# A change to a kernel

A Trainium2 kernel in raw Bass. Each change is traced through the code before it is run; then its result is given, and at the end why.

## The inputs

From the reference program:

~~~python
D_MODEL = 1024
BATCH = 1
SEQ = 512
DEPTH = 2
GRID_W = 64
CTX_LEN = 256
CHUNK = 64
EPS = 1e-6
N_MOD = 6
HY_WIDTH = D_MODEL // 4
HY_ORDER = 2
HY_SHORT = 3
HY_EMB = 33
HY_HIDDEN = 64
HY_FAST_DECAY = 0.3
HY_SLOW_DECAY = 1.5
HY_TARGET = 1e-2
GDN_HEADS = D_MODEL // 256
GDN_DK = 128
GDN_DV = 128
GDN_SHORT = 3
RET_HEADS = D_MODEL // 256
RET_DK = 64
RET_DV = 64
ROPE_BASE = 10000.0
MIX_WIDTH = HY_WIDTH + GDN_HEADS * GDN_DV + RET_HEADS * RET_DV
FFN_HIDDEN = ((8 * D_MODEL + 3 * 256 - 1) // (3 * 256)) * 256
IN_SIZES = (
    3 * HY_WIDTH,
    2 * GDN_HEADS * GDN_DK + GDN_HEADS * GDN_DV,
    GDN_HEADS * GDN_DV,
    2 * GDN_HEADS,
    2 * GDN_HEADS,
    RET_HEADS * RET_DK,
    RET_HEADS * RET_DK,
    RET_HEADS * RET_DV,
    RET_HEADS * RET_DV,
)
IN_WIDTH = sum(IN_SIZES)
kernel_name = 'hybrid_hyena_gdn_retention_dit'
~~~

The reference program's inputs, by name, type and shape:

~~~text
x: float32 [1, 512, 1024]
c: float32 [1, 1024]
ctx: float32 [1, 256, 1024]
c_ctx: float32 [1024]
mod_w: float32 [2, 1024, 6144]
mod_b: float32 [2, 6144]
norm1_g: float32 [2, 1024]
w_in: float32 [2, 1024, 3856]
hy_conv_w: float32 [2, 3, 768]
hy_conv_b: float32 [2, 768]
hy_f_w1: float32 [2, 33, 64]
hy_f_b1: float32 [2, 64]
hy_f_freq1: float32 [2, 64]
hy_f_w2: float32 [2, 64, 64]
hy_f_b2: float32 [2, 64]
hy_f_freq2: float32 [2, 64]
hy_f_w3: float32 [2, 64, 1024]
hy_bias: float32 [2, 2, 256]
gdn_conv_w: float32 [2, 3, 1536]
gdn_a_log: float32 [2, 2, 4]
gdn_dt_bias: float32 [2, 2, 4]
gdn_norm_g: float32 [2, 128]
ret_decay_logit: float32 [2, 2, 4]
w_out: float32 [2, 1024, 1024]
norm2_g: float32 [2, 1024]
ffn_w_in: float32 [2, 1024, 5632]
ffn_w_out: float32 [2, 2816, 1024]
final_norm_g: float32 [1024]
~~~

## The kernel

This version passes the check below. Parts that the changes do not touch are left out, as marked.

~~~python
import math
from contextlib import ExitStack
import numpy as np
import concourse.bass as bass
from concourse import mybir
F32 = mybir.dt.float32
BF16 = mybir.dt.bfloat16
F32R = mybir.dt.float32r
ALU = mybir.AluOpType
ACT = mybir.ActivationFunctionType
P = 128
D = 1024
DC = D // P
CTX = 256
LAT = 512
TOK = CTX + LAT
DEPTH = 2
FF = 2816
FC = FF // P
HYW = 256
HEADS = 4
# ... lines 22 to 24 left out
SEG = {"ctx": (0, CTX), "lat": (CTX, LAT)}
BLK = 2048
RING = 3
HY_COL, QKV_COL, Z_COL, AB_COL = 0, 768, 2304, 2816
RQ_COL, RK_COL, RV_COL, RG_COL = 2832, 3088, 3344, 3600
N_MODB, N_OUTB, N_FIB, N_FOB = 24, 4, FC, 2 * DC
IN_BLOCKS = [HY_COL, HY_COL + 256, HY_COL + 512, RQ_COL, RK_COL, RV_COL, RG_COL] \
    + [QKV_COL + 256 * i for i in range(6)] + [Z_COL, Z_COL + 256]
N_INB = len(IN_BLOCKS)
MODB, N1G, N2G, FNG = 0, 48, 56, 64
HCW, HCB, GCW, GNG = 72, 90, 96, 132
ALOG, DTB, RLOG, EPSC, EPSQ = 136, 144, 152, 160, 161
NPAR = 164
# ... lines 38 to 44 stand in the diff
PI_IN = 3.1415925
WORK = 22528
W_TAB, W_K, W_CONV, W_RAW, W_TOK = 0, 8192, 14336, 17408, 19724
W_RQK, W_RV, W_RC, W_ROPE, W_D, W_DT, W_P = 0, 3072, 4608, 8576, 9600, 12672, 14208
W_RM = 17280
W_QKV, W_G, W_GRAW, W_GSQ = 0, 9216, 9216, 9216 + 3 * 772
# ... lines 51 to 55 left out
    def did(self, key=None):
        self.n += 1
        if key is not None:
            self.values[(self.name, key)] = self.n
        return self.sem, 1
    def at(self, *key):
        return self.sem, self.values.get((self.name, key[0] if len(key) == 1 else key), 1)
def backbone(nc, values, tokens, cond, weights, w_ab, layer_params, filter_params, mats, level_masks,
             tab_lat, tab_ctx, win_lat, win_ctx, zpos, ret_tab, rope_tab, out):
    with ExitStack() as stack:
        def sb(name, shape, dt=F32):
            return stack.enter_context(nc.sbuf_tensor(name, shape, dt))
        def semaphore(name):
            return stack.enter_context(nc.semaphore(name))
        xT = sb("xT", [P, DC, TOK])
        ring = sb("ring", [P, RING, BLK])
        tmp_at = nc.sbuf_base
        tmp = sb("tmp", [P, 4, 512])
        area = nc.sbuf_base
        hT = sb("hT", [P, DC, TOK])
        mix = sb("mix", [P, DC, TOK])
        work = sb("work", [P, WORK])
        def over(name, shape, at):
            return nc.alloc_sbuf_tensor_at(name, shape, F32R, offset=area + 4 * at)
        hid = [over("hid_hi", [P, FC, LAT], DC * 2 * LAT), over("hid_lo", [P, FC, LAT], DC * 2 * LAT + FC * LAT)]
        hmod = [over("hmod_hi", [P, DC, LAT], 0), over("hmod_lo", [P, DC, LAT], DC * LAT)]
# ... lines 82 to 88 stand in the diff
                    nc.alloc_sbuf_tensor_at("in_lo", [P, 2, DC * P], F32R, offset=tmp_at)]
        mat = sb("mat", [P, 8, P])
        lev = sb("lev", [P, 2, P + 64 * (NLEV - 1)], BF16)
        par = sb("par", [P, NPAR])
        wab = sb("wab", [P, DC * 16])
# ... lines 94 to 98 left out
        rstd = sb("rstd", [P, TOK])
        gs = sb("gs", [P, 10, CHUNKS, 8])
        lam = sb("lam", [P, 4, 8])
# ... lines 102 to 107 stand in the diff
            v = work[:, at:at + n]
            if len(shape) == 2:
                return v.rearrange("p (a b) -> p a b", b=shape[1])
            if len(shape) == 3:
                return v.rearrange("p (a b c) -> p a b c", b=shape[1], c=shape[2])
            return v
        ident = mat[:, IDENT, :]
        ones = mat[:, ONES, :]
        eps = par[:, EPSC:EPSC + 1]
        epsq = par[:, EPSQ:EPSQ + 1]
        landed = [semaphore(f"weights_landed_{i}") for i in range(RING)]
# ... lines 119 to 126 left out
        S = {(e, p): Steps(semaphore(f"{e}_{p}_steps"), f"{e}_{p}", values) for e in engines for p in PARTS}
# ... lines 128 to 136 left out
        def stages():
            for l in range(DEPTH):
# ... lines 139 to 151 left out
                yield "out", l
                for seg in (("lat", "ctx") if l == 0 else ("lat",)):
                    yield "norm2_" + seg, l
                    yield "ffn_in_" + seg, l
# ... lines 156 to 163 stand in the diff
        N_LAYER = N_MODB + N_INB + N_OUTB + N_FIB + N_FOB
        OFFSET = {"mod": 0, "in": N_MODB, "out": N_MODB + N_INB, "fi": N_MODB + N_INB + N_OUTB,
                  "fo": N_MODB + N_INB + N_OUTB + N_FIB}
        STREAM, POSITION = [], {}
        for l_ in range(DEPTH):
# ... lines 169 to 172 left out
            for s_ in (("lat", "ctx") if l_ == 0 else ("lat",)):
                for part, count in (("fi", N_FIB), ("fo", N_FOB)):
                    for i in range(count):
                        POSITION[l_, part + "_" + s_, i] = len(STREAM)
# ... lines 177 to 188 stand in the diff
        OF_ROWS = {POSITION[l_, "fo_" + s_, i] for l_ in range(DEPTH)
                   for s_ in (("lat", "ctx") if l_ == 0 else ("lat",)) for i in range(N_FOB)}
        def piece(q):
# ... lines 192 to 198 stand in the diff
                raw = ring[:, n % RING, P * k0:P * k1].rearrange("p (k c) -> p k c", c=P)
            else:
                k0, k1 = 0, DC
                raw = ring[:, n % RING, :].rearrange("p (k c) -> p k c", k=DC)[:, :, P * m:P * m + P]
            parts = [w[:, q % 2, 0:P * (k1 - k0)].rearrange("p (k c) -> p k c", c=P)
                     for w in (in_parts if n in OF_IN else wpart)]
            return n, k0, k1 - k0, raw, parts
        def wait_block(eng, n):
            eng.wait_ge(landed[n % RING], 16 * (n // RING + 1))
        def segs(l, both=False):
            return ["lat", "ctx"] if (l == 0 or both) else ["lat"]
# ... lines 210 to 251 left out
        def units_of(l, c):
            at = sum(len(segs(l, both=(k >= 4))) for k in range(c))
            return list(enumerate(segs(l, both=(c >= 4)), at))
        def squares():
# ... lines 256 to 265 stand in the diff
            return 1 - n if n < 2 else CHUNKS + 1 - n
        def need_o(l, n):
            return l < DEPTH - 1 or n >= 2
        def flat(v):
            return v.rearrange("p h c -> p (h c)")
        def group(d):
# ... lines 272 to 276 left out
            for i, k in enumerate(("S", "Sgl")):
                o = 3072 + (2 * d + i) * 512
                g[k] = hTf[:, o:o + 512].rearrange("p (h c) -> p h c", c=P)
            return g
# ... lines 281 to 288 stand in the diff
            return v.unsqueeze(2).broadcast_to([P, HEADS, P])
        def all_heads(m):
            return m.unsqueeze(1).broadcast_to([P, HEADS, P])
# ... lines 292 to 295 left out
        block = stack.enter_context(nc.Block())
        @block.sync
        def _(sp):
# ... lines 299 to 301 left out
            for n, at in enumerate(STREAM):
                if n == 2 * RING:
                    sp.dma_start(xT[:, :, :], tokens).then_inc(tokens_in, 16)
                if n >= RING:
                    if (n - RING, 1) in PIECE:
                        sp.wait_ge(*S["vector", "proj"].at("lo", PIECE[n - RING, 1]))
                    else:
                        sp.wait_ge(*S["tensor", "proj"].at("block", n - RING))
                sp.dma_start(ring[:, n % RING, :], weights[at, :, :]).then_inc(landed[n % RING], 16)
            sp.wait_ge(*S["vector", "proj"].at("final", 7))
            sp.dma_start(out, hT[:, :, CTX:TOK]).then_inc(stored, 16)
            sp.wait_ge(stored, 16)
        @block.tensor
        def _(pe):
            T = S["tensor", "proj"]
            V = S["vector", "proj"]
            A = S["scalar", "proj"]
            def mod(l):
# ... lines 320 to 329 left out
                for b in range(N_MODB):
# ... lines 331 to 333 left out
                    for m in range(2):
                        q = PIECE[n, m]
                        k0, kc, parts = piece(q)[1], piece(q)[2], piece(q)[4]
# ... lines 337 to 343 left out
                        mm.then_inc(*T.did(("piece", q)))
# ... lines 345 to 352 left out
            def norm(name, l, sgs):
                for s in sgs:
                    t0, w = SEG[s]
                    for k in range(DC):
                        pe.wait_ge(*A.at(name, l, s, "sq", k))
                        sq = norm_area(name, s)[:, k, :]
# ... lines 359 to 375 stand in the diff
                    wait_block(pe, n)
                    for m in range(2):
                        ss = sgs_of(item)
                        for s in ss:
                            free = evac(item - 3, s) if item >= 3 and s in sgs_of(item - 3) else None
# ... lines 381 to 388 stand in the diff
                        lambda i, s: A.at("hy", l, i, s))
            def ret_proj(l):
                both = lambda i: segs(l, both=(i in (2, 3)))
                columns("ret", l, "in", (3, 4), both, hT, lambda i, s: A.at("ret", l, i, s))
# ... lines 393 to 406 left out
                for m in range(2):
                    for s in segs(l):
                        item = 4 + m
                        free = A.at("ret", l, item - 3, s) if s in both(item - 3) else None
                        product("ret", l, item, m, n, s, hT, DC, free)
                T.values[(T.name, ("block", n))] = T.n
            def gdn_proj(l):
                def between(i):
                    if i == 1:
                        gate_sums(l)
                    if 3 <= i < 11:
                        head_norm(l, i - 3)
                both = lambda i: segs(l, both=(4 <= i < 12))
                for item in range(16):
                    q = PIECE[block_no(l, "in", 7 + item // 2), item % 2]
                    pe.wait_ge(*V.at("lo", q))
# ... lines 423 to 432 left out
            def split_product(q, out_, src, k_at, start=True, stop=True, made=None):
                n, k0, kc, raw, parts = piece(q)
                for i, (a, b) in enumerate(((1, 0), (0, 1), (0, 0))):
                    for k in range(kc):
                        if made is not None and i < 2:
                            pe.wait_ge(*made[b](k))
                        mm = pe.matmul(out_, parts[a][:, k, :], src(b, k_at + k), start=(start and i == 0 and k == 0),
                                       stop=(stop and i == 2 and k == kc - 1))
                return mm
            def out_proj(l):
                for item in range(DC):
                    q = PIECE[block_no(l, "out", item // 2), item % 2]
                    pe.wait_ge(*V.at("lo", q))
                    for s in segs(l):
# ... lines 447 to 449 left out
                        split_product(q, ps[:, item % 3 + (0 if s == "lat" else 3), 0:w],
                                      lambda b, k: mixp[b][:, k, t0:t0 + w], 0,
                                      made=(lambda k: A.at("mix_hi", l, k), lambda k: V.at("mix_lo", l, k))
# ... lines 453 to 455 left out
            def ffn_in(l, s):
                w = SEG[s][1]
                for item in range(2 * FC):
                    q = PIECE[block_no(l, "fi_" + s, item // 2), item % 2]
                    pe.wait_ge(*V.at("lo", q))
                    if item >= 6:
                        pe.wait_ge(*(V if item % 2 else A).at("fi", l, s, item - 6))
                    split_product(q, ps[:, item % 6, 0:w], lambda b, k: hmod[b][:, k, 0:w], 0,
                                  made=(lambda k: A.at("h_hi", l, s, k), lambda k: V.at("h_lo", l, s, k))
                                  if item == 0 else None)\
                        .then_inc(*T.did(("fi", l, s, item)))
                    T.values[(T.name, ("piece", q))] = T.n
            def ffn_out(l, s):
                w = SEG[s][1]
                for item in range(DC):
                    for part in range(4):
                        q = PIECE[block_no(l, "fo_" + s, 2 * item + part // 2), part % 2]
# ... lines 473 to 480 stand in the diff
            def filters(l, s):
# ... lines 482 to 496 left out
                for t in range(nt):
# ... lines 498 to 503 left out
                    yield
                tab = tables(s)
                sd = sum_diff(s)
                pe.wait_ge(tables_in, tables_count(("mod" if s == "lat" else "filter_ctx"), l))
# ... lines 508 to 520 stand in the diff
                tab = tables(s)
                conv = wk(W_CONV, 4, TOK)
                tok = wk(W_TOK, 4, 512)
                yf = wk(W_RAW, 4, 512)
# ... lines 525 to 564 left out
            def retention(l):
                rqk = wk(W_RQK, 4, TOK)
                rv = wk(W_RV, CHUNKS, 256)
                pr = wk(W_P, 6, 512)
                pe.wait_ge(tables_in, tables_count("ret_proj", l))
                for c in range(4):
# ... lines 571 to 580 stand in the diff
                for s, h, chunks in ret_work(l):
                    t0, w = SEG[s]
# ... lines 583 to 603 left out
                for s in segs(l):
                    w = SEG[s][1]
                    for p in range(2):
                        oc, cc, sq, rs = ret_out(s, p)
# ... lines 608 to 611 left out
                    for p in range(2):
                        oc, cc, sq, rs = ret_out(s, p)
# ... lines 614 to 617 left out
            TG, VG, AG, GG = (S[e, "gdn"] for e in engines)
            def gate_sums(l):
# ... lines 620 to 627 left out
                mm.then_inc(*TG.did((l, "gc")))
            def head_norm(l, c):
                for u, s in units_of(l, c):
# ... lines 631 to 633 left out
                    if u >= 2:
                        pe.wait_ge(*AG.at(l, "sqrt", u - 2))
# ... lines 636 to 644 stand in the diff
                G = [group(d) for d in range(2)]
                def bank(d, i):
                    return ps[:, 4 * d + i, :]
                def turned(out_, src):
# ... lines 649 to 651 left out
                def decay(n, d):
# ... lines 653 to 657 left out
                    four(bank(d, 0), lambda h: G[d]["Ag"][:, h, :], lambda h: mat[:, GT if d == 0 else LT, :])\
                        .then_inc(*TG.did((l, n, d, "dec")))
                def gram(n, d):
                    cs = slice(P * chunk_of(n, d), P * chunk_of(n, d) + P)
                    pe.wait_ge(*AG.at(l, n, d, "dec"))
                    four(bank(d, 0), lambda h: qkv[:, 4 + h, cs], lambda h: qkv[:, 4 + h, cs])\
                        .then_inc(*TG.did((l, n, d, "G")))
                def scores(n, d):
                    cs = slice(P * chunk_of(n, d), P * chunk_of(n, d) + P)
                    pe.wait_ge(*VG.at(l, n, d, "L"))
                    if need_o(l, n):
                        four(bank(d, 0), lambda h: qkv[:, h, cs], lambda h: qkv[:, 4 + h, cs])\
                            .then_inc(*TG.did((l, n, d, "A")))
                def v_turned(n, d):
                    cs = slice(P * chunk_of(n, d), P * chunk_of(n, d) + P)
                    pe.wait_ge(*AG.at(l, n, d, "k"))
                    turned(bank(d, 0), lambda h: qkv[:, 8 + h, cs]).then_inc(*TG.did((l, n, d, "v")))
# ... lines 675 to 691 left out
                for n in range(CHUNKS + 1):
# ... lines 693 to 736 left out
                    for d in range(2):
# ... lines 738 to 740 left out
                        turned(bank(d, 0), lambda h: qkv[:, 4 + h, cs]).then_inc(*TG.did((l, n, d, "k")))
# ... lines 742 to 744 left out
                    between = {1: (v_turned, 0), 2: (gates, 0), 3: (attn_turned, 0), 4: (decay, 1), 5: (gram, 1), 6: (scores, 1)}
                    for i in range(1, NLEV):
                        part, ahead = between.get(i, (None, 0))
                        for d in range(2):
# ... lines 749 to 754 left out
                            mm.then_inc(*TG.did((l, n, d, "P", i)))
                        if part and n + ahead < CHUNKS:
                            part(n + ahead, 0)
                        for d in range(2):
# ... lines 759 to 766 left out
                            mm.then_inc(*TG.did((l, n, d, "XP", i)))
                        if part and n + ahead < CHUNKS:
                            part(n + ahead, 1)
# ... lines 770 to 785 stand in the diff
                elif stage == "norm1":
                    norm("norm1", l, ["lat", "ctx"])
                elif stage == "filter_ctx":
                    for _ in filters(l, "ctx"):
# ... lines 790 to 816 left out
        def _(act):
            T, V, A, G = (S[e, "proj"] for e in engines)
            TH, VH, AH, GH = (S[e, "hyena"] for e in engines)
            TR, VR, AR, GR = (S[e, "ret"] for e in engines)
            TG, VG, AG, GG = (S[e, "gdn"] for e in engines)
# ... lines 822 to 878 left out
            def gdn_proj(l):
                qkv = wk(W_QKV, 12, TOK)
                act.wait_ge(*G.at("halo", l, "gd"))
                def silu(i):
                    act.wait_ge(*V.at("gd", l, i, "conv"))
                    ss = segs(l, both=(i >= 4))
                    lo = min(SEG[s][0] for s in ss)
                    act.activation(qkv[:, i, lo:TOK], qkv[:, i, lo:TOK], ACT.Silu).then_inc(*AG.did(("gds", l, i)))
                q0 = PIECE[block_no(l, "in", 7), 0]
                split_hi(q0)
                for k in range(DC):
                    act.activation(hpart[0][:, k, :], hT[:, k, :], ACT.Copy).then_inc(*A.did(("hT_hi", l, k)))
# ... lines 891 to 914 left out
                        silu(11)
# ... lines 916 to 927 stand in the diff
            def out_proj(l):
                q0 = PIECE[block_no(l, "out", 0), 0]
                split_hi(q0)
# ... lines 931 to 940 left out
            def ffn_in(l, s):
# ... lines 942 to 948 stand in the diff
                        if i >= 2:
                            act.wait_ge(*V.at("fi", l, s, item - 3))
                        act.activation(tmp[:, i % 2, 0:w], ps[:, item % 6, 0:w], ACT.Silu)\
                            .then_inc(*A.did(("fi", l, s, item)))
                    else:
                        act.wait_ge(*V.at("fi", l, s, item))
                        act.activation(hid[0][:, i, 0:w], tmp[:, 2 + i % 2, 0:w], ACT.Copy)\
# ... lines 956 to 972 stand in the diff
                    act.activation(modrow[:, b % 2, :], ps[0:4, b % 2, 0:256], ACT.Copy)\
                        .then_inc(*A.did(("modrow", l, b)))
                    if b in FILTERS_ACT:
# ... lines 976 to 978 left out
            def filters(l, s):
# ... lines 980 to 983 left out
                for i in range(2):
                    act.wait_ge(*VH.at(l, s, "arg", i))
                    act.activation(hb, arg, ACT.Sin).then_inc(*AH.did((l, s, "sin", i)))
                    yield
                K = spectrum()
                for j in range(nt):
# ... lines 990 to 1001 stand in the diff
                for t in range(nt):
# ... lines 1003 to 1009 left out
            def retention(l):
                rc = work[:, W_RC:W_RC + 3968]
                act.wait_ge(tables_in, tables_count("ret_proj", l))
                for h in range(HEADS):
                    dt, tmp = decay_of(h)
# ... lines 1015 to 1022 left out
                for s in segs(l):
                    w = SEG[s][1]
                    for p in range(2):
                        oc, cc, sq, rs = ret_out(s, p)
                        last = list(ret_work(l))[-1]
# ... lines 1028 to 1065 left out
            def head_roots(l, c):
                for u, s in units_of(l, c):
# ... lines 1068 to 1071 left out
                    act.activation(roots()[:, u % 2, 0:w], ps[:, 6 + u % 2, 0:w], ACT.Sqrt,
                                   bias=epsq if c < 4 else eps, scale=float(P) if c < 4 else 1.0)\
                        .then_inc(*AG.did((l, "sqrt", u)))
            def gdn(l):
                G_ = [group(d) for d in range(2)]
                def moved(to, n, d, b, step, key, func=ACT.Copy, scale=1.0):
                    act.wait_ge(*TG.at(l, n, d, *step))
# ... lines 1079 to 1082 left out
                for n in range(CHUNKS + 1):
# ... lines 1084 to 1095 left out
                    for i in range(NLEV):
# ... lines 1097 to 1103 left out
                            if i == 4 and n + 1 < CHUNKS:
                                moved("dec", n + 1, d, 0, ("dec",), ("dec",), ACT.Exp)
# ... lines 1106 to 1128 stand in the diff
                        act.wait_ge(start_in, 48)
                        act.activation(condT[:, :, :], condT[:, :, :], ACT.Silu).then_inc(*A.did("silu_c"))
                        act.activation(cond_parts[:, 4 * DC:4 * DC + P], ones, ACT.Copy).then_inc(*A.did())
# ... lines 1132 to 1165 left out
        def _(dve):
            T, V, A, G = (S[e, "proj"] for e in engines)
            TH, VH, AH, GH = (S[e, "hyena"] for e in engines)
            TR, VR, AR, GR = (S[e, "ret"] for e in engines)
            TG, VG, AG, GG = (S[e, "gdn"] for e in engines)
            def step(ins, steps, key=None):
                ins.then_inc(*steps.did(key))
                dve.wait_ge(steps.sem, steps.n)
            def mod(l):
# ... lines 1175 to 1178 left out
                filt = filters(l, "lat")
                for b in range(N_MODB):
# ... lines 1181 to 1187 stand in the diff
                dve.wait_ge(*T.at("turned", l, N_MODB - 1))
                rows_of = ps[:, 7, 0:192].rearrange("p (c r e) -> p c r e", r=2, e=2)
# ... lines 1190 to 1233 left out
            def hy_proj(l):
# ... lines 1235 to 1253 left out
                    dve.wait_ge(*T.at("rv", l, c))
                    dve.tensor_copy(rv[:, c, :], ps[:, 6 + c % 2, 0:256]).then_inc(*V.did(("rv", l, c)))
# ... lines 1256 to 1261 stand in the diff
                step(dve.tensor_copy(gs[:, 5, :, :], ab[:, :, 8:16]), VG, (l, "ab"))
            def gates_a(l):
# ... lines 1264 to 1281 left out
            def head_scale(l, c):
                for u, s in units_of(l, c):
                    w = SEG[s][1]
                    dve.wait_ge(*AG.at(l, "sqrt", u))
                    rs = roots()[:, u % 2, 0:w]
                    dve.reciprocal(rs, rs).then_inc(*VG.did((l, "nrec", u)))
            def gdn_proj(l):
                qkv = wk(W_QKV, 12, TOK)
                q0 = PIECE[block_no(l, "in", 7), 0]
# ... lines 1291 to 1313 left out
            def split_lo(q):
                n, k0, kc, raw, parts = piece(q)
                dve.wait_ge(*A.at("hi", q))
                dve.tensor_tensor(parts[1], raw, parts[0].bitcast(F32), ALU.subtract).then_inc(*V.did(("lo", q)))
            def out_proj(l):
                q0 = PIECE[block_no(l, "out", 0), 0]
                split_lo(q0)
                for k in range(DC):
                    lo = 0 if l == 0 else CTX
# ... lines 1323 to 1332 left out
            def ffn_in(l, s):
# ... lines 1334 to 1341 stand in the diff
                        dve.wait_ge(*T.at("fi", l, s, item))
                        dve.wait_ge(*A.at("fi", l, s, item - 1))
                        step(dve.tensor_tensor(h, ps[:, item % 6, 0:w], tmp[:, i % 2, 0:w], ALU.mult), V,
                             ("fi", l, s, item))
                        dve.wait_ge(*A.at("hid_hi", l, s, i))
                        dve.tensor_tensor(hid[1][:, i, 0:w], h, hid[0][:, i, 0:w].bitcast(F32), ALU.subtract)\
# ... lines 1348 to 1354 stand in the diff
                            split_lo(q0 + 4 * i + part + 1)
                    dve.wait_ge(*T.at("fo", l, s, i, 3))
                    residual(("fo", l, s, i), i, s, 40, i % 6)
            def filters(l, s):
# ... lines 1359 to 1378 left out
                dve.wait_ge(tables_in, tables_count(("mod" if s == "lat" else "filter_ctx"), l))
# ... lines 1380 to 1483 left out
            def gdn(l):
# ... lines 1485 to 1511 left out
                        dve.tensor_copy(g["S"], bank(d, 3)).then_inc(*VG.did((l, n, d, "S")))
                    else:
                        dve.wait_ge(*GG.at(l, n, d, "Sgl"))
                        dve.tensor_tensor(g["S"], g["Sgl"], bank(d, 3), ALU.add).then_inc(*VG.did((l, n, d, "S")))
# ... lines 1516 to 1529 left out
                for n in range(CHUNKS):
# ... lines 1531 to 1546 left out
                    for i in range(1, NLEV):
                        for d in range(2):
                            g = G_[d]
                            dve.wait_ge(*TG.at(l, n, d, "P", i))
                            mask = lev[:, d, P + 64 * (i - 1):P + 64 * i].rearrange("p (n b) -> p n b", b=1 << i)\
                                .unsqueeze(1).broadcast_to([P, HEADS, 64 >> i, 1 << i])
                            dve.tensor_tensor(packed(g["P"], i), joined(bank(d, 1), d, i), mask, ALU.mult)\
                                .then_inc(*VG.did((l, n, d, "P", i)))
                        for d in range(2):
                            g = G_[d]
                            dve.wait_ge(*TG.at(l, n, d, "XP", i))
# ... lines 1558 to 1566 left out
                                attention(n + 1, d)
                for d in range(2):
# ... lines 1569 to 1586 stand in the diff
                elif stage == "norm1":
                    norm("norm1", l, ["lat", "ctx"])
# ... lines 1589 to 1617 left out
        def _(pool):
            T, V, A, G = (S[e, "proj"] for e in engines)
            TH, VH, AH, GH = (S[e, "hyena"] for e in engines)
            TR, VR, AR, GR = (S[e, "ret"] for e in engines)
            TG, VG, AG, GG = (S[e, "gdn"] for e in engines)
# ... lines 1623 to 1627 left out
            def filters(l, s):
                L = SEG[s][1]
                nt = L // P
                o = 0 if s == "lat" else 1536
# ... lines 1632 to 1639 stand in the diff
                    .then_inc(tables_in, 16)
                hp, hn = halves(s)
# ... lines 1642 to 1660 left out
            def retention(l):
                rc = work[:, W_RC:W_RC + 3968]
                pool.wait_ge(tables_in, tables_count("ret_proj", l))
                for h in range(HEADS):
                    dt, tmp = decay_of(h)
# ... lines 1666 to 1782 left out
        lo, hi = math.log(1e-2) / 1.5, math.log(1e-2) / 0.3
        w = np.exp(-t[:, None] * np.abs(np.linspace(lo, hi, HYW))[None, :])
        w = w.reshape(L // P, P, HYW)
        first = w[0:1].copy()
        first[0, 0] = 0
# ... lines 1788 to 1790 left out
    for L, at in ((LAT, 0), (CTX, LAT)):
# ... lines 1792 to 1818 left out
    blocks = []
# ... lines 1820 to 1889 left out
~~~

## The check

Each version is built for the chip and then run in the instruction-level simulator with its race detector on. The run must end, and the outputs must be finite and agree with the reference within bounds. A version can fail by a data race, a semaphore race, a deadlock, NaN or inf, wrong values, a read of memory that it has not written, or a refusal by the build. The simulator fills memory that was never written with NaN and refuses most reads of bytes that still belong to an earlier tile. The race detector takes semaphore waits and drains, with what follows from them, as order. Queue order serves between TensorE's matmuls and transposes, except in the row-tile case below; on another engine it does not order a compute instruction's write after an earlier compute instruction's read, whatever the distance. It also counts as data races, when nothing orders them, two engines on one PSUM bank and 32-partition quadrant, reads included; two matmuls from different row tiles of one tiling mode into one bank and quadrant; and two Pool instructions in which different Q7 cores both read or both write the same 16 partitions, the cores being counted from each operand's start partition. A wait on an engine's compute instruction covers its earlier compute instructions. Most reads of SBUF or PSUM bytes last written under another tensor's name are refused, padding included.

## Change 1, to the kernel above

~~~diff
--- before.py
+++ after.py
@@ -38,7 +38,9 @@
 IDENT, ONES, PERM, BD64, LE, GT, GE, LT = range(8)
 FW1, FW2, FW3, FVEC, FBIAS = 0, 64, 128, 1152, 1156
 NFP = FBIAS + 512
-FILTERS_PE, FILTERS_DVE, FILTERS_ACT = (3, 8, 12, 15, 17, 19), (5, 10, 14, 17, 19, 21), (6, 11)
+FILTERS_PE = (1, 4, 7, 8, 9, 10, 13, 15, 17, 19)
+FILTERS_DVE = (2, 5, 8, 9, 10, 11, 12)
+FILTERS_ACT = (3, 6, 14, 16, 18, 20)
 MAGIC = 1.5 * 2.0 ** 23
 TWO_PI_HI = 6.28125
 TWO_PI_LO = 2 * math.pi - 6.28125
@@ -82,7 +84,8 @@
         mixp = [over("mix_hi", [P, DC, TOK], 2 * DC * TOK), over("mix_lo", [P, DC, TOK], 3 * DC * TOK)]
         w_at = DC * 2 * LAT + 2 * FC * LAT
         wpart = [over("w_hi", [P, 2, DC * P], w_at), over("w_lo", [P, 2, DC * P], w_at + 2 * DC * P)]
-        mod_parts = [over("mod_hi", [P, 2, BLK // 2], 1024), over("mod_lo", [P, 2, BLK // 2], 1024 + BLK)]
+        mod_parts = [[over(f"mod_{part}_{i}", [P, BLK // 2], BLK // 2 * at) for i, at in enumerate(places)]
+                     for part, places in (("hi", (1, 2, 3)), ("lo", (4, 5, 11)))]
         part_at = 2 * DC * TOK + W_HPART
         hpart = [over("h_hi", [P, DC, TOK], part_at), over("h_lo", [P, DC, TOK], 0)]
         in_parts = [over("in_hi", [P, 2, DC * P], part_at + DC * TOK),
@@ -102,6 +105,7 @@
         ps = stack.enter_context(nc.psum_tensor("ps", [P, 8, 512], F32))
         mixf = mix[:, :, :].rearrange("p a b -> p (a b)")
         hTf = hT[:, :, :].rearrange("p a b -> p (a b)")
+        ab_rows = tmp[0:16, :, :].rearrange("p a b -> p (a b)")[:, 0:TOK]
         modrow = hTf[0:4, 0:512].rearrange("p (i c) -> p i c", i=2)
         def wk(at, *shape):
             n = int(np.prod(shape))
@@ -156,8 +160,8 @@
                     yield "ffn_out_" + seg, l
             yield "final", DEPTH - 1
         ORDER = list(stages())
-        def chained(stage):
-            return stage.startswith("ffn_in")
+        def chained(e, stage):
+            return stage.startswith("ffn_in") or e == "tensor" and (stage.startswith("ffn_out") or stage == "hy_proj")
         def before(stage):
             i = ORDER.index(stage)
             return ORDER[i - 1] if i else None
@@ -177,12 +181,13 @@
                         STREAM.append(N_LAYER * l_ + OFFSET[part] + i)
         def block_no(l, part, i):
             return POSITION[l, part, i]
-        PIECES = [(n, m) for l_ in range(DEPTH)
-                  for part, first, count in [("mod", 0, N_MODB), ("in", 7, N_INB), ("out", 0, N_OUTB)]
-                  + [(p_ + "_" + s_, 0, c_)
-                                                          for s_ in (("lat", "ctx") if l_ == 0 else ("lat",))
-                                                          for p_, c_ in (("fi", N_FIB), ("fo", N_FOB))]
-                  for n in (POSITION[l_, part, i] for i in range(first, count)) for m in range(2)]
+        PIECES = []
+        for l_ in range(DEPTH):
+            cut_parts = [("mod", 0, N_MODB), ("in", 7, N_INB), ("out", 0, N_OUTB)]
+            for s_ in (("lat", "ctx") if l_ == 0 else ("lat",)):
+                cut_parts += [("fi_" + s_, 0, N_FIB), ("fo_" + s_, 0, N_FOB)]
+            for part, first, count in cut_parts:
+                PIECES += [(POSITION[l_, part, i], m) for i in range(first, count) for m in range(2)]
         PIECE = {p_: q for q, p_ in enumerate(PIECES)}
         OF_MOD = {POSITION[l_, "mod", i] for l_ in range(DEPTH) for i in range(N_MODB)}
         OF_IN = {POSITION[l_, "in", i] for l_ in range(DEPTH) for i in range(7, N_INB)}
@@ -192,7 +197,7 @@
             n, m = PIECES[q]
             if n in OF_MOD:
                 cut = [v.rearrange("p (k c) -> p k c", c=256) for v in
-                       [ring[:, n % RING, BLK // 2 * m:BLK // 2 * (m + 1)]] + [w[:, q % 2, :] for w in mod_parts]]
+                       [ring[:, n % RING, BLK // 2 * m:BLK // 2 * (m + 1)]] + [w[q % 3][:, :] for w in mod_parts]]
                 return n, 4 * m, 4, cut[0], cut[1:]
             if n in OF_ROWS:
                 k0, k1 = ((0, 6), (6, 11))[m]
@@ -256,10 +261,13 @@
             return wk(W_GSQ, 2, 512)
         def roots():
             return wk(W_GSQ + 1024, 2, 512)
-        def out_units(l):
-            for h in range(HEADS):
-                for s in segs(l):
-                    yield h, s
+        def head_squares_of():
+            return {"lat": wk(W_G, HEADS, LAT), "ctx": wk(W_G + HEADS * LAT, HEADS, CTX)}
+        def head_roots_of():
+            at = W_G + HEADS * TOK
+            return {"lat": work[:, at:at + LAT], "ctx": work[:, at + LAT:at + TOK]}
+        def norm_place(s, h):
+            return ps[:, 2 + h, 0:LAT] if s == "lat" else ps[:, (6 + h) % 8, 0:CTX]
         def chunk_of(n, d):
             if d == 0:
                 return n
@@ -281,8 +289,6 @@
         oacc = hTf[:, 0:4 * TOK].rearrange("p (h t) -> p h t", t=TOK)
         def joined(v, d, i):
             return v.rearrange("p h (n t b) -> p h n t b", t=2, b=1 << i)[:, :, :, d, :]
-        def joined_of(v, d, i):
-            return v.rearrange("p (n t b) -> p n t b", t=2, b=1 << i)[:, :, d, :]
         def packed(v, i):
             return v.rearrange("p (h n b) -> p h n b", h=HEADS, b=1 << i)
         def per_head(v):
@@ -359,17 +365,19 @@
                         mm = pe.matmul(ps[:, 0 if s == "lat" else 1, 0:w], ones, sq,
                                        start=(k == 0), stop=(k == DC - 1))
                     mm.then_inc(*T.did((name, l, s)))
-            def product(name, l, item, m, n, s, src, kc, free, cols=None):
+            def product(name, l, item, m, n, s, src, kc, free):
                 t0, w = SEG[s]
                 bank = item % 3 + (0 if s == "lat" else 3)
                 if free is not None:
                     pe.wait_ge(*free)
                 wv = ring[:, n % RING, :].rearrange("p (k c) -> p k c", c=256)
                 for k in range(kc):
+                    if item == 0:
+                        pe.wait_ge(*A.at("norm1", l, s, "h", k))
                     mm = pe.matmul(ps[:, bank, 0:w], wv[:, k, P * m:P * m + P], src[:, k, t0:t0 + w],
                                    start=(k == 0), stop=(k == kc - 1))
                 mm.then_inc(*T.did((name, l, item, s)))
-            def columns(name, l, part, blocks, sgs_of, src, evac, kc=DC, between=None):
+            def columns(name, l, part, blocks, sgs_of, src, evac, kc=DC):
                 item = 0
                 for b in blocks:
                     n = block_no(l, part, b)
@@ -381,8 +389,6 @@
                             product(name, l, item, m, n, s, src, kc, free)
                         if m == 1:
                             T.values[(T.name, ("block", n))] = T.n
-                        if between is not None:
-                            between(item)
                         item += 1
             def hy_proj(l):
                 columns("hy", l, "in", range(0, 3), lambda i: segs(l), hT,
@@ -473,8 +479,13 @@
                         pe.wait_ge(*V.at("lo", q))
                         if part == 0 and item >= 6:
                             pe.wait_ge(*V.at("fo", l, s, item - 6))
-                        split_product(q, ps[:, item % 6, 0:w], lambda b, k: hid[b][:, k, 0:w],
-                                      11 * (part // 2) + piece(q)[1], start=(part == 0), stop=(part == 3))\
+                        if part == 0 and item == 0:
+                            pe.wait_ge(*A.at("fi", l, s, 2 * FC - 2))
+                        at = 11 * (part // 2) + piece(q)[1]
+                        split_product(q, ps[:, item % 6, 0:w], lambda b, k: hid[b][:, k, 0:w], at,
+                                      start=(part == 0), stop=(part == 3),
+                                      made=(lambda k: A.at("hid_hi", l, s, at + k),
+                                            lambda k: V.at("hid_lo", l, s, at + k)) if item == 0 else None)\
                             .then_inc(*T.did(("fo", l, s, item, part)))
                         T.values[(T.name, ("piece", q))] = T.n
             TH, VH, AH, GH = (S[e, "hyena"] for e in engines)
@@ -508,13 +519,14 @@
                 pe.wait_ge(*VH.at(l, s, "bias"))
                 pe.wait_ge(*GH.at(l, s, "diff", nt - 1))
                 for j in range(nt):
-                    for i, b in ((0, 6), (1, 0)):
+                    for i, b in ((0, 6), (1, 5)):
                         if j >= 1:
                             pe.wait_ge(*AH.at(l, s, "K", i, j - 1))
                         for t in range(nt):
                             mm = pe.matmul(ps[:, b, :], tab[:, i, t, P * j:P * j + P], sd[:, i, t, :],
                                            start=(t == 0), stop=(t == nt - 1))
                         mm.then_inc(*TH.did((l, s, "K", i, j)))
+                    yield
             def long_conv(l, s):
                 t0, L = SEG[s]
                 nt = L // P
@@ -571,10 +583,14 @@
                     pe.matmul(ps[:, c, :], mat[:, PERM, :], rqk[:, c, CTX:TOK], start=True, stop=True)\
                         .then_inc(*TR.did((l, "perm", c)))
                 pe.wait_ge(params_in, 32 * (l + 1))
+                for b, (t0, w) in zip((6, 7), (SEG["lat"], SEG["ctx"])):
+                    for k in range(DC):
+                        mm = pe.matmul(ps[0:16, b, 0:w], wab[:, 16 * k:16 * k + 16], hT[:, k, t0:t0 + w],
+                                       start=(k == 0), stop=(k == DC - 1))
+                    mm.then_inc(*T.did(("ab_row", l, b)))
+                pe.wait_ge(*V.at("ab_row", l, 7))
                 for c in range(CHUNKS):
-                    for k in range(DC):
-                        mm = pe.matmul(ps[:, 6, 16 * c:16 * c + 16], hT[:, k, P * c:P * c + P],
-                                       wab[:, 16 * k:16 * k + 16], start=(k == 0), stop=(k == DC - 1))
+                    mm = pe.transpose(ps[:, 6, 16 * c:16 * c + 16], ab_rows[:, P * c:P * c + P], ident[0:16, 0:16])
                 mm.then_inc(*T.did(("ab", l)))
                 pe.wait_ge(*VR.at(l, "rope", 3))
                 pe.wait_ge(*S["vector", "gdn"].at(l, "ab"))
@@ -636,9 +652,9 @@
                     pe.wait_ge(*AG.at(l, "nsq", u))
                     pe.matmul(ps[:, 6 + u % 2, 0:w], ones, squares()[:, u % 2, 0:w], start=True, stop=True)\
                         .then_inc(*TG.did((l, "nrm", u)))
-            def four(out_, lhs, rhs, start=True, stop=True, skip=False):
+            def four(out_, lhs, rhs):
                 for h in range(HEADS):
-                    mm = pe.matmul(out_[:, P * h:P * h + P], lhs(h), rhs(h), start=start, stop=stop)
+                    mm = pe.matmul(out_[:, P * h:P * h + P], lhs(h), rhs(h), start=True, stop=True)
                 return mm
             def gdn(l):
                 qkv = wk(W_QKV, 12, TOK)
@@ -770,16 +786,21 @@
                         for d in range(2):
                             x_turned(n, d, i)
             def gdn_out(l):
-                osq = wk(W_G, 2, 512)
-                for u, (h, s) in enumerate(out_units(l)):
+                osq, rs = head_squares_of(), head_roots_of()
+                for s in segs(l):
                     w = SEG[s][1]
-                    if u >= 2:
-                        pe.wait_ge(*AG.at(l, "osqrt", u - 2))
-                    pe.wait_ge(*AG.at(l, "osq", u))
-                    pe.matmul(ps[:, u % 2, 0:w], ones, osq[:, u % 2, 0:w], start=True, stop=True)\
-                        .then_inc(*TG.did((l, "onrm", u)))
+                    for h in range(HEADS):
+                        pe.wait_ge(*AG.at(l, "osq", s, h))
+                        mm = pe.matmul(ps[32 * h:32 * h + 32, 0 if s == "lat" else 1, 0:w], ones[:, 0:32],
+                                       osq[s][:, h, :], start=True, stop=True)
+                    mm.then_inc(*TG.did((l, "onrm", s)))
+                for s in segs(l):
+                    pe.wait_ge(*VG.at(l, "orec", s))
+                    for h in range(HEADS):
+                        pe.matmul(norm_place(s, h), ones[32 * h:32 * h + 1, :], rs[s][32 * h:32 * h + 1, :],
+                                  start=True, stop=True).then_inc(*TG.did((l, "ospread", s, h)))
             for stage, l in ORDER:
-                if before((stage, l)) and not chained(stage):
+                if before((stage, l)) and not chained("tensor", stage):
                     fence(pe, before((stage, l)))
                 if stage == "mod":
                     mod(l)
@@ -916,12 +937,10 @@
             def split_hi(q):
                 n, k0, kc, raw, parts = piece(q)
                 wait_block(act, n)
-                if q >= 2:
-                    act.wait_ge(*T.at("piece", q - 2))
+                depth = 3 if n in OF_MOD else 2
+                if q >= depth:
+                    act.wait_ge(*T.at("piece", q - depth))
                 act.activation(parts[0], raw, ACT.Copy).then_inc(*A.did(("hi", q)))
-            def next_piece(q, last):
-                if q < last:
-                    split_hi(q + 1)
             def mix_hi(l, k):
                 lo = 0 if l == 0 else CTX
                 act.activation(mixp[0][:, k, lo:TOK], mix[:, k, lo:TOK], ACT.Copy).then_inc(*A.did(("mix_hi", l, k)))
@@ -942,7 +961,7 @@
                 w = SEG[s][1]
                 q0 = PIECE[block_no(l, "fi_" + s, 0), 0]
                 for item in range(2 * FC):
-                    next_piece(q0 + item, q0 + 2 * FC - 1)
+                    split_hi(q0 + item + 1)
                     i = item // 2
                     if item % 2 == 0:
                         act.wait_ge(*T.at("fi", l, s, item))
@@ -956,17 +975,17 @@
                             .then_inc(*A.did(("hid_hi", l, s, i)))
             def ffn_out(l, s):
                 q0 = PIECE[block_no(l, "fo_" + s, 0), 0]
-                for q in range(q0, q0 + 2 * N_FOB):
+                for q in range(q0 + 1, q0 + 2 * N_FOB):
                     split_hi(q)
             def mod(l):
                 filt = filters(l, "lat")
                 q0 = PIECE[block_no(l, "mod", 0), 0]
-                split_hi(q0)
-                split_hi(q0 + 1)
+                for q in range(3):
+                    split_hi(q0 + q)
                 for b in range(N_MODB):
-                    if b + 1 < N_MODB:
-                        split_hi(q0 + 2 * b + 2)
-                        split_hi(q0 + 2 * b + 3)
+                    for q in (2 * b + 3, 2 * b + 4):
+                        if q < 2 * N_MODB:
+                            split_hi(q0 + q)
                     act.wait_ge(*T.at("block", block_no(l, "mod", b)))
                     if b >= 2:
                         act.wait_ge(*T.at("turned", l, b - 2))
@@ -990,12 +1009,13 @@
                     kj = K[:, j, :].rearrange("p (n c) -> p n c", n=2)
                     for i in range(2):
                         act.wait_ge(*TH.at(l, s, "K", i, j))
-                        src = ps[:, 0 if i else 6, :].rearrange("p (n c) -> p n c", n=2)
+                        src = ps[:, 5 if i else 6, :].rearrange("p (n c) -> p n c", n=2)
                         if i == 0:
                             act.activation(kj[:, :, 0:256], src, ACT.Copy).then_inc(*AH.did())
                             act.activation(kj[:, :, 512:768], src, ACT.Copy).then_inc(*AH.did((l, s, "K", i, j)))
                         else:
                             act.activation(kj[:, :, 256:512], src, ACT.Copy).then_inc(*AH.did((l, s, "K", i, j)))
+                    yield
             def long_conv(l, s):
                 nt = SEG[s][1] // P
                 tok = wk(W_TOK, 4, 512)
@@ -1106,23 +1126,21 @@
                         for d in range(2):
                             moved("Y", n, d, 3, ("YT", i), ("Y", i))
             def gdn_out(l):
-                osq, rs = wk(W_G, 2, 512), wk(W_G + 1024, 2, 512)
-                units = list(out_units(l))
+                osq, rs = head_squares_of(), head_roots_of()
+                for s in segs(l):
+                    t0, w = SEG[s]
+                    for h in range(HEADS):
+                        act.activation(osq[s][:, h, :], oacc[:, h, t0:t0 + w], ACT.Square)\
+                            .then_inc(*AG.did((l, "osq", s, h)))
+                for s in segs(l):
+                    w = SEG[s][1]
+                    act.wait_ge(*TG.at(l, "onrm", s))
+                    act.activation(rs[s], ps[:, 0 if s == "lat" else 1, 0:w], ACT.Sqrt, bias=eps, scale=1.0 / P)\
+                        .then_inc(*AG.did((l, "osqrt", s)))
                 for k in (0, 1, 6, 7):
                     mix_hi(l, k)
-                for u, (h, s) in enumerate(units):
-                    t0, w = SEG[s]
-                    if u >= 2:
-                        act.wait_ge(*TG.at(l, "onrm", u - 2))
-                    act.activation(osq[:, u % 2, 0:w], oacc[:, h, t0:t0 + w], ACT.Square)\
-                        .then_inc(*AG.did((l, "osq", u)))
-                    act.wait_ge(*TG.at(l, "onrm", u))
-                    if u >= 2:
-                        act.wait_ge(*VG.at(l, "omul", u - 2))
-                    act.activation(rs[:, u % 2, 0:w], ps[:, u % 2, 0:w], ACT.Sqrt, bias=eps, scale=1.0 / P)\
-                        .then_inc(*AG.did((l, "osqrt", u)))
             for stage, l in ORDER:
-                if before((stage, l)) and not chained(stage):
+                if before((stage, l)) and not chained("scalar", stage):
                     fence(act, before((stage, l)))
                 if stage == "mod":
                     if l == 0:
@@ -1181,7 +1199,7 @@
                     for m in range(2):
                         split_lo(PIECE[block_no(l, "mod", b), m])
                     if b in FILTERS_DVE:
-                        next(filt)
+                        next(filt, None)
                 for _ in filt:
                     pass
                 dve.wait_ge(params_in, 32 * (l + 1))
@@ -1256,6 +1274,9 @@
             def rows(v):
                 return v.unsqueeze(1).broadcast_to([P, CHUNKS, 8])
             def gate_inputs(l):
+                for b, (t0, w) in zip((6, 7), (SEG["lat"], SEG["ctx"])):
+                    dve.wait_ge(*T.at("ab_row", l, b))
+                    dve.tensor_copy(ab_rows[:, t0:t0 + w], ps[0:16, b, 0:w]).then_inc(*V.did(("ab_row", l, b)))
                 ab = ps[:, 6, 0:96].rearrange("p (c x) -> p c x", x=16)
                 dve.wait_ge(*T.at("ab", l))
                 step(dve.tensor_tensor(gs[:, 1, :, :], ab[:, :, 0:8], rows(par[:, DTB:DTB + 8]), ALU.add), VG)
@@ -1334,8 +1355,7 @@
                 w = SEG[s][1]
                 q0 = PIECE[block_no(l, "fi_" + s, 0), 0]
                 for item in range(2 * FC):
-                    if item < 2 * FC - 1:
-                        split_lo(q0 + item + 1)
+                    split_lo(q0 + item + 1)
                     if item % 2:
                         i = item // 2
                         h = tmp[:, 2 + i % 2, 0:w]
@@ -1348,7 +1368,6 @@
                             .then_inc(*V.did(("hid_lo", l, s, i)))
             def ffn_out(l, s):
                 q0 = PIECE[block_no(l, "fo_" + s, 0), 0]
-                split_lo(q0)
                 for i in range(DC):
                     for part in range(4):
                         if 4 * i + part < 2 * N_FOB - 1:
@@ -1569,18 +1588,20 @@
                     state(CHUNKS - 1, d)
                     output(CHUNKS - 1, d)
             def gdn_out(l):
-                rs = wk(W_G + 1024, 2, 512)
-                for u, (h, s) in enumerate(out_units(l)):
+                rs = head_roots_of()
+                for s in segs(l):
+                    dve.wait_ge(*AG.at(l, "osqrt", s))
+                    step(dve.reciprocal(rs[s], rs[s]), VG, (l, "orec", s))
+                for s in segs(l):
                     t0, w = SEG[s]
-                    dve.wait_ge(*AG.at(l, "osqrt", u))
-                    step(dve.reciprocal(rs[:, u % 2, 0:w], rs[:, u % 2, 0:w]), VG)
-                    o = oacc[:, h, t0:t0 + w]
-                    step(dve.scalar_tensor_tensor(o, o, par[:, GNG:GNG + 1], rs[:, u % 2, 0:w], ALU.mult, ALU.mult),
-                         VG, (l, "omul", u))
-                    z = mix[:, 2 + h, t0:t0 + w]
-                    step(dve.tensor_tensor(z, z, o, ALU.mult), VG)
+                    for h in range(HEADS):
+                        dve.wait_ge(*TG.at(l, "ospread", s, h))
+                        o = oacc[:, h, t0:t0 + w]
+                        step(dve.scalar_tensor_tensor(o, o, par[:, GNG:GNG + 1], norm_place(s, h), ALU.mult, ALU.mult), VG)
+                        z = mix[:, 2 + h, t0:t0 + w]
+                        step(dve.tensor_tensor(z, z, o, ALU.mult), VG)
             for stage, l in ORDER:
-                if before((stage, l)) and not chained(stage):
+                if before((stage, l)) and not chained("vector", stage):
                     fence(dve, before((stage, l)))
                 if stage == "mod":
                     mod(l)
@@ -1632,8 +1653,6 @@
                 n0 = 0 if s == "lat" else LAT
                 pool.dma_start(mixf[0:64, o:o + NFP], filter_params[l, :, :]).then_inc(filter_in, 16)
                 pool.dma_start(mixf[0:64, o + NFP:o + NFP + L], zpos[:, n0:n0 + L]).then_inc(filter_in, 16)
-                if s == "lat":
-                    pool.wait_ge(*T.at("block", block_no(l, "mod", 4)))
                 o += NFP + 4 * L
                 pool.dma_start(mixf[:, o:o + 256 * (nt + 1)], win_lat if s == "lat" else win_ctx).then_inc(tables_in, 16)
                 pool.dma_start(work[:, W_TAB:W_TAB + 4 * nt * L], tab_lat if s == "lat" else tab_ctx)\
~~~

### Trace

1. Hunks in order.
- `FILTERS_*`: new blocks at which each engine steps its filter generator.
- `mod_parts`: three F32R buffers per part, at places (1,2,3) and (4,5,11) × 1024 words.
- `ab_rows`: view of `tmp[0:16]`, 768 columns.
- `chained(e, stage)`: TensorE skips the fence before `ffn_out*` and `hy_proj`.
- `PIECES`: rewritten loop. `piece`: mod slot becomes `q % 3`.
- `head_squares_of`, `head_roots_of`, `norm_place` added; `joined_of` removed.
- PE `product`: wait on `norm1 h k` at item 0. `columns`, `four`: unused arguments dropped.
- PE `ffn_out`: new waits on `fi`, `hid_hi`, `hid_lo`.
- PE filters: bank 0 becomes 5, `yield` per j.
- PE retention: `ab` rows into banks 6, 7, then transposes into bank 6.
- PE `gdn_out`: column-tiled sums into banks 0/1, one-row matmuls into `norm_place`.
- ACT `split_hi` depth 3; `ffn_in` splits one piece further; `ffn_out` starts at q0+1; `mod` runs three ahead; filters read bank 5.
- ACT and DVE `gdn_out` rewritten; DVE `gate_inputs` copies into `ab_rows`; DVE `split_lo` shifted like ACT.
- Pool filters: wait on mod block 4 removed.

2. `PIECES`. The order is mod, in 7.., out, then fi/fo per segment, as before. Same indices.

3. `mod_parts` placement, in words from `area`. Hi: 1024–4095. Lo: 4096–6143, inside `hT` (6144 words), and 11264–12287, inside `mix` at `mixf` 5120–6143. The pool's lat filter data ends at `o` = 1668 + 2048 = 3716, plus 256×5 = 4996. That is below 5120, so nothing overlaps for lat. `modrow` sits at words 0–511.

4. Mod pipeline depth. `split_hi(q)` waits `piece q-3` before overwriting slot `q % 3`. At b=0 ACT splits q0+3 and q0+4, needing PE pieces q0 and q0+1, which need `lo` of pieces whose `hi` was made in the prologue. Piece q0+4 is in block 2, ring slot 2, already loaded. At b=1, piece q0+6 is block 3; SP waits `lo` of block 0, done. At b=22 the pieces are 47 and 48; 48 is guarded out. DVE `split_lo(q)` waits `hi q`, which follows `piece q-3`, so the lo slot is free too. No cycle.

5. Filter stepping. PE takes ten steps, at 1, 4, 7–10, 13, 15, 17, 19; the four late ones suit K j=0..3. ACT takes sin at 3, 6 and K at 14, 16, 18, 20. PE K j+1 waits `AH K i j`: j=0 is issued at PE block 13, copied at ACT 14, awaited at PE 15. ACT at b=14 has already split pieces up to block 16, so PE block 15 is fed. Bank 5 against other users in `mod` (banks 0, 1, 7 printed): the PE lines of `mod` and `filters` are left out.

6. Removed fence before `hy_proj` on PE. Item 0 waits `A norm1 s h k` for each k and segment in `segs(l)`. Banks 0 and 1 were norm1 sums. Item 1 writes bank 1, the ctx sum. At l=0, item 0 has waited on ctx `h`. At l=1 `segs` is lat only while `norm1` covers both; whether lat `h` follows the read of bank 1 depends on the ACT and DVE `norm` lines, which are left out.

7. Removed fence before `ffn_out` on PE. Item 0 writes bank 0. Its last `ffn_in` user is item 42 (42 % 6 = 0), read by ACT's Silu, key `fi 2*FC-2`, and the wait is added. Bank 1 (item 43) is read by DVE before `hid_lo 21`; item 0 part 3 has `at` = 17, kc = 5, so it waits k = 21 with b = 1 at i = 1. That also covers DVE's reads of banks 3 and 5; ACT's reads of banks 2 and 4 precede item 42. The extra `split_hi(q0+44)` is the first fo piece and waits `piece q-2`. Closed.

8. `ab` rows. `wab[:, 16k:16k+16]` is the stationary operand, output on partitions 0–15, N = 512 and 256. DVE copies bank 6 then bank 7 into `tmp`; PE waits `V ab_row 7`, which covers the copy of bank 6, before transposing into bank 6. An fp32 transpose of [16,128] gives [128,16], matching the old layout. Earlier users of `tmp` and banks 6, 7 are in other stages behind a fence.

9. `gdn_out` space. `osq` spans 9216–12287, `rs` 12288–13055, under `WORK` 22528. ACT writes `osq` for the segments PE reads. Head h's sum goes to partitions 32h..32h+31 of bank 0 or 1: column tiles in different quadrants, each with `start=True`. All 128 partitions are written before Sqrt reads them.

10. The spread matmuls. `ones[32h:32h+1, :]` and `rs[s][32h:32h+1, :]` start at partition 32h, so each h is a different row tile. The output covers 128 partitions. Do two row tiles write one bank? The Trainium skill, PSUM — Partial Sum Buffer, states that different row tiles may not access one bank at the same time, and software must order them. Banks by hand:
- lat: h=0→2, h=1→3, h=2→4, h=3→5.
- ctx: h=0→6, h=1→7, h=2→0, h=3→1.
All eight differ, so no pair among the spreads shares a bank.

11. Ctx h=2 and h=3 overwrite banks 0 and 1. Earlier accesses there are the sum matmuls and ACT's Sqrt reads. PE waits `VG orec ctx`; DVE's ctx reciprocal waits `AG osqrt ctx`, which covers `osqrt lat`; each Sqrt waited `TG onrm s`. The chain orders both the earlier matmuls and the ACT reads before the overwrite. Banks 2–7 were last used in `gdn`, behind the fence.

12. DVE reads in `gdn_out`. `scalar_tensor_tensor` has one PSUM input, `norm_place`, and waits `ospread s h`. While it reads bank 2, PE writes banks 3 onward. DVE reaches its first read after both reciprocals, and ACT's PSUM reads have ended by then. The in-place write of `oacc` follows ACT's Squares through `osqrt`. `mix_hi` touches k = 0, 1, 6, 7, disjoint from `mix[:, 2+h]`. It writes `mixp[0]`, words 0–6143 of `work`, below `osq`.

13. Names. `tmp` words are aliased by `in_lo`, but `ab_rows` is written under `tmp` before the transpose. `mod_lo_2` covers `mixf` 5120–6143; later reads of `mix` there need a fresh write under `mix`, and those writers are left out. The ctx filter data ends at 1536+1668+1024+768 = 4996.

14. Pool wait removed. The table DMAs into `work` and `mixf` now issue earlier. The old wait was on a block of the same stage, so any ordering against the previous stage came from the pool's fence or through PE. The pool's stage loop is left out.

15. Weighing. No printed line shows a certain fault. The possible ones are the unfenced `hy_proj` at l=1 on bank 1, the filter interleave with bank 5, the pool wait, and a build refusal of the one-row operands or the partition-96 tiles, all decided by unseen lines or the builder. The riskiest new access is the ctx spread into banks 0 and 1, closed by `pe.wait_ge(*VG.at(l, "orec", s))`. The forecast is a pass, with a data race the likeliest failure.

Verdict before the run: it passes the check (chance of passing: 62 in 100).

### Result

The version passed the check.

## Why change 1 passed

A near version failed with a data race:

~~~text
PsumBankConflict: PSUM bank conflict (core 0): PE WRITE(ps) and the earlier PE WRITE(ps) both use PSUM bank 6, partitions 0-31, and nothing orders them: the earlier instruction is PE instruction #3365 and engine PE is only synchronized with PE instructions through #3360. PSUM collision: two Tensor Engine matmuls from different row tiles (stationary operands at SBUF partitions 0 and 32, tiling mode 32x128) write the same PSUM bank quadrant (partitions 0-127 and 0-127) without ordering. The PE array runs different row tiles of one tiling mode concurrently; on trn2 this is NRT error 1004 (PSUM_COLLISION) at 4 or more fp32 columns per matmul and silently wrong sums at 1-2 columns.
[cut]
~~~

From that version to this one:

~~~diff
--- before.py
+++ after.py
@@ -268,5 +268,5 @@
             return {"lat": work[:, at:at + LAT], "ctx": work[:, at + LAT:at + TOK]}
         def norm_place(s, h):
-            return ps[:, 2 + h, 0:LAT] if s == "lat" else ps[:, 6 + h // 2, CTX * (h % 2):CTX * (h % 2) + CTX]
+            return ps[:, 2 + h, 0:LAT] if s == "lat" else ps[:, (6 + h) % 8, 0:CTX]
         def chunk_of(n, d):
             if d == 0:
@@ -1596,5 +1596,5 @@
                     t0, w = SEG[s]
                     for h in range(HEADS):
-                        dve.wait_ge(*TG.at(l, "ospread", s, h if s == "lat" else h | 1))
+                        dve.wait_ge(*TG.at(l, "ospread", s, h))
                         o = oacc[:, h, t0:t0 + w]
                         step(dve.scalar_tensor_tensor(o, o, par[:, GNG:GNG + 1], norm_place(s, h), ALU.mult, ALU.mult), VG)
~~~

The weakest place was the spread in PE `gdn_out`. `ones[32 * h:32 * h + 1, :]` starts at partition 32h, so each head is a different row tile. Each output covers all 128 partitions, and no wait stands between heads.

The deciding rule is in the Trainium skill, PSUM — Partial Sum Buffer: different row tiles may not use one bank at the same time, and software must order them. The message agrees, including error 1004 at 4 or more columns.

`norm_place` keeps the rule by giving every spread its own bank. `2 + h` yields banks 2, 3, 4, 5 for lat, and `(6 + h) % 8` yields 6, 7, 0, 1 for ctx. The reuse of banks 0 and 1 is ordered by `pe.wait_ge(*VG.at(l, "orec", s))`. That step follows `osqrt`, which follows `onrm`.

The near version used `ps[:, 6 + h // 2, ...]`, which put ctx heads 0 and 1 in bank 6 at columns 0 and 256. Disjoint columns do not help. The message names bank 6 and stationary operands at partitions 0 and 32, which fits that pair. Likely #3360 is the last ctx sum, four lat spreads follow, and #3365 is ctx head 0. Heads 2 and 3 in bank 7 would meet the same rule (not reported). The passing version was not run on a chip.

The trace in hindsight. Step 10 decided it: eight spreads, eight banks, under the row-tile rule. Step 11 closed the reuse of banks 0 and 1. Step 15 named that reuse as riskiest, whereas the near version failed on step 10's rule.

Step 12's "PE writes banks 3 onward" is short: PE writes banks 3 to 7, then 0 and 1. None is bank 2, so the finding stands.

Left-out lines or guesses carried step 4's "ring slot 2", step 5's assignment of steps to K, step 8's "behind a fence", and steps 6, 13 and 14. The pass settles these for the check, along with the doubt about one-row operands and partition-96 tiles. Step 4's slot number is not right for both layers: by the printed counts layer 0 streams 24 + 15 + 4 + 2 × 38 = 119 blocks, and 119 is not a multiple of `RING`, so mod block 2 falls in another slot in layer 1. The step needs only that the block is loaded, so its finding stands.

To carry over. When a change adds back-to-back matmuls whose stationary operands start at different multiples of 32 partitions, list the PSUM bank of each. Two of one tiling mode that write one bank and quadrant need a semaphore wait or an explicit drain between them, or separate banks, even at disjoint columns.
